# A change to a kernel

A Trainium2 kernel in raw Bass. Each change is traced through the code before it is run; then its result is given, and at the end why.

## The inputs

From the reference program:

~~~python
D_MODEL = 1024
BATCH = 1
SEQ = 256
DEPTH = 1
POOL_WINDOWS = (2, 4, 8, 16)
POOL_GROUPS = len(POOL_WINDOWS)
POOL_WIDTH = D_MODEL // 2
POOL_GROUP_DIM = POOL_WIDTH // POOL_GROUPS
ATTN_HEADS = 8
HEAD_DIM = 64
ATTN_WIDTH = ATTN_HEADS * HEAD_DIM
MOBA_BLOCK = 256
MOBA_TOPK = 3
MOBA_Q_CHUNK = 64
ROPE_THETA = 500000.0
ROT_DIM = HEAD_DIM // 4
N_BRANCHES = 2
IN_PROJ_WIDTH = POOL_WIDTH + 3 * ATTN_WIDTH + N_BRANCHES * D_MODEL
PEER_HEADS = 8
PEER_NKEYS = 128
PEER_EXPERTS = PEER_NKEYS * PEER_NKEYS
PEER_QDIM = 256
PEER_HALF = PEER_QDIM // 2
PEER_TOPK = 16
PEER_TOKEN_CHUNK = 128
EPS = 1e-6
NEG = -1e30
CHUNK = 64
N_HEADS_A = 8
N_HEADS_B = 8
D_A = N_HEADS_A * HEAD_DIM
D_B = N_HEADS_B * HEAD_DIM
D_MIX = D_A + D_B
N_LEFT_CHUNKS = 8
BAND_CHUNKS = N_LEFT_CHUNKS + 1
REL_CLIP = 128
Q_BLOCK = 128
D_FF = 2816
CONV_WIDTH = 3
LN_EPS = 1e-5
DEEPNORM_ALPHA = (2.0 * DEPTH) ** 0.25
DEEPNORM_BETA = (8.0 * DEPTH) ** -0.25
PROJ_COLS = 3 * D_A + N_HEADS_A + 3 * D_B
def setup_inputs(seed=0):
    out = dict(first_inputs(seed))
    for name, value in second_inputs(seed + 1).items():
        if name != "x":
            out[name + "_2"] = value
    return out
def setup_inputs(seed=0):
    import zlib
    import numpy as np
    out = dict(_drawn_inputs(seed))
    spreads = {}
    factors = {'b_ada': 4.549,
     'norm_mix_g': 8.0,
     'pool_scale': 3.049,
     'norm_ffn_g': 18.483,
     'norm_final_g': 2.731,
     'b_forget_2': 37.784,
     'rel_bias_2': 3.541,
     'ln1_b_2': 2.828,
     'conv_b_2': 6.493,
     'ln2_b_2': 2.839}
    for name, (base, spread) in spreads.items():
        noise = np.random.default_rng([zlib.crc32(name.encode()), seed]).standard_normal(out[name].shape)
        drawn = base * np.exp(spread * noise) if base else spread * noise
        out[name] = __import__('jax').numpy.asarray(drawn.astype(out[name].dtype))
    for name, factor in factors.items():
        out[name] = (out[name] * factor).astype(out[name].dtype)
    return out
~~~

## The kernel

This version passes the check below. Parts that the changes do not touch are left out, as marked.

~~~python
from collections import deque
from contextlib import ExitStack
import numpy as np
import concourse.bass as bass
from concourse import mybir
F32 = mybir.dt.float32
F32R = mybir.dt.float32r
U32 = mybir.dt.uint32
ALU = mybir.AluOpType
ACT = mybir.ActivationFunctionType
AX = mybir.AxisListType
P = 128
T = 256
D = 1024
KD = D // P
SLOT = 4096
NSLOT = 6
NW = 4
HI = 8
# ... lines 20 to 37 left out
COLS_AT, COLS_N = offsets(COLS)
def chunk_table():
    first = [("ada", 0, 0), ("ada", 2, 1), ("in", 0, 4), ("ada", 1, 2), ("ada", 3, 3), ("in", 1, 0), ("in", 2, 2),
# ... lines 41 to 62 stand in the diff
EARLY_HEADS = 2
TOKEN_CHUNKS = (("in", 0), ("in", 3), ("in2", 2), ("in2", 5))
def row_buffers():
    queue, had, out = deque(FIRST_BUFS), {}, [(QUERIES_BUF, None)]
# ... lines 67 to 72 left out
ROW_BUFS = row_buffers()
# ... lines 74 to 107 left out
class Mark:
    def __init__(self, sem, step=1):
        self.sem, self.step, self.n, self.at, self.settled = sem, step, 0, {}, False
    def put(self, name):
        self.n += self.step
        assert self.at.get(name, self.n) == self.n, name
        assert self.settled == (name in self.at), name
        self.at[name] = self.n
        return self.sem, self.step
    def of(self, name):
        return self.at[name] if self.settled else 1
    def settle(self):
        self.n, self.settled = 0, True
class Engine:
    def __init__(self, e):
        self.e, self.passed = e, {}
    def wait_ge(self, mark, name):
        n = mark.of(name)
        if self.passed.get(mark.sem.name, 0) < n:
            self.passed[mark.sem.name] = n
            self.e.wait_ge(mark.sem, n)
# ... lines 129 to 131 left out
class Banks:
    def __init__(self, where):
        self.free, self.where = [(b, ()) for b in range(8)], where
    def take(self, pe, name):
        b, events = self.free.pop(0)
        self.where[name] = b
# ... lines 138 to 140 left out
    def give(self, name, mark, event, *more):
        self.free.append((self.where[name], ((mark, event), *more)))
def build(nc, x_in, c_in, consts, bands_in, bmask_in, cols, relb, rows, w_ada, w_in, w_pool, w_br, w_out, w_q, keysT, uv, w_in2, w_f2,
          w_out2, w_up, w_down, out, sums):
    with ExitStack() as ctx:
        def sb(name, shape, dt=F32):
            return ctx.enter_context(nc.sbuf_tensor(name, shape, dt))
        def sem(name):
            return ctx.enter_context(nc.semaphore(name))
        with nc.sbuf_tensor("ring_r", [P, NSLOT * SLOT], F32R) as ring_r:
            pass
        ring = sb("ring", [P, NSLOT * SLOT])
# ... lines 153 to 155 left out
        with nc.sbuf_tensor("h_r", [P, KD, T], F32R) as h_r:
            pass
        h_sb = sb("h_sb", [P, KD, T])
        with nc.sbuf_tensor("h2t_r", [P, KD, T], F32R) as h2t_r:
            pass
        h2t = sb("h2t", [P, 2, D])
        with nc.sbuf_tensor("area_r", [P, 6 * 1024], F32R) as area_r:
            pass
        area = sb("area", [P, 6 * 1024])
        with nc.sbuf_tensor("util_r", [P, 8 * 1024], F32R) as util_r:
# ... lines 166 to 170 left out
        with nc.sbuf_tensor("small_r", [P, 1024], F32R) as small_r:
# ... lines 172 to 178 left out
        ps = [ctx.enter_context(nc.psum_tensor(f"ps{i}", [P, 512], F32)) for i in range(8)]
# ... lines 180 to 188 left out
        ALL, tile = slice(0, T), [slice(0, P), slice(P, T)]
        slots = [ring[:, i * SLOT:(i + 1) * SLOT] for i in range(NW)] + [util[:, 0:SLOT], util[:, SLOT:2 * SLOT]]
        slots += [ring[:, i * SLOT:(i + 1) * SLOT] for i in (4, 5)]
        slots_r = [ring_r[:, i * SLOT:(i + 1) * SLOT] for i in range(NW)] + [util_r[:, 0:SLOT], util_r[:, SLOT:2 * SLOT]]
        sources = {"ada": w_ada, "in": w_in, "br": w_br, "out": w_out, "q": w_q, "in2": w_in2, "out2": w_out2,
                   "up": w_up, "down": w_down}
        def quarter(q):
            kind, i, slot, z = QUARTERS[q]
            if kind in ("br", "out2"):
                def part(v):
                    return v.rearrange("p (k n) -> p k n", k=4)[:, :, z * 256:(z + 1) * 256]
            elif kind == "down":
                def part(v):
                    return v.rearrange("p (k n) -> p k n", k=4)[:, z:z + 1, :]
            else:
# ... lines 204 to 210 stand in the diff
        wp = h2t[:, 0, 0:512]
        csig, crow = h2t[:, 0, :], h2t[:, 1, :]
        A3r = area_r[:, :].rearrange("p (g j t) -> p g j t", g=6, j=4)
# ... lines 214 to 230 left out
        last_rows = {s: max(n for n, (b, _) in enumerate(ROW_BUFS) if b[0] == s) for s in range(NSLOT)}
        bm = util[:, 0:3072].rearrange("p (h n) -> p h n", h=8)
        bmask = util[:, 3072:3456]
        qa, ka, qb, kb = A3[:, 0], A3[:, 1], A3[:, 2], A3[:, 3]
        va = area[:, 4096:5120].rearrange("p (s n) -> p s n", s=2)
# ... lines 236 to 253 left out
        def col(n, tt, what):
            c = 48 + 8 * tt + ("first", "sum", "squares", "part", "root", "rstd", "rstd alpha").index(what)
            return mx[:, c:c + 1]
        fz, fe, fl = small[0:8, 0:256], small[0:8, 256:512], small[0:8, 512:768]
        cum, ncum = stat[0:8, 0:256], stat[0:8, 256:512]
        hid_hi, hid_lo = three(util_r, 0, KF), three(area_r, 0, KF)
        vbuf = prob[:, :, :].rearrange("p a n -> p (a n)")[:, 0:1024].rearrange("p (a j t) -> p a j t", a=2, j=2)
# ... lines 261 to 267 stand in the diff
        spread_sums = Mark(sem("s_sums"), 16)
        stored = Mark(sem("s_stored"), 16)
        high = Mark(sem("s_high"))
        low = Mark(sem("s_low"))
        done = Mark(sem("s_pe"))
        acted = Mark(sem("s_act"))
        made = Mark(sem("s_dve"))
        marks = [*loaded, *half_loaded.values(), *once.values(), *arrived_in.values(), spread_sums, stored, high, low, done, acted, made]
        where = {}
        def bank(name):
            return ps[where.get(name, 0)]
        def pair(name):
            return bank(name)[:, :].rearrange("p (j t) -> p j t", j=2)
        def unit(kind, i, z):
            return ("quarter", QUARTER[kind, i, z + 1])
# ... lines 283 to 313 left out
        def sync(e):
            sp = Engine(e)
            def load(n):
                kind, i, slot, _ = CHUNKS[n]
                earlier = [c for c in CHUNKS[:n] if c[2] == slot]
                if N_FIRST <= n < N_FIRST + NW:
                    sp.wait_ge(done, ("rows", last_rows[slot]))
                elif (kind, i) == ("q", 1):
                    sp.wait_ge(done, ("quarter", 35))
                elif (kind, i) == ("q", 2):
                    sp.wait_ge(done, ("quarter", 39))
                elif (kind, i) == ("q", 3):
                    sp.wait_ge(made, ("merge", 3))
                elif earlier:
                    sp.wait_ge(*released(*earlier[-1][0:2]))
                src = keysT if kind == "keys" else sources[kind][i]
                e.dma_start(slots[slot][:, 0:src.shape[-1]], src).then_inc(*loaded[slot].put((kind, i)))
# ... lines 331 to 334 left out
            def load_half(kind, i, z):
                slot = SLOT_OF[kind, i]
                part = slice(2048 * z, 2048 * z + 2048)
                e.dma_start(slots[slot][:, part], sources[kind][i][:, part]).then_inc(
                    *(loaded[slot] if z else half_loaded[kind, i]).put((kind, i)))
# ... lines 340 to 343 left out
            for kind, i in (("ada", 1), ("ada", 3)):
                load_half(kind, i, 0)
                load_half(kind, i, 1)
            load_half("in", 0, 1)
# ... lines 348 to 350 left out
            sp.wait_ge(made, ("crow", 1))
            e.dma_start(wp, w_pool).then_inc(*once["wp"].put(0))
            for n in range(6, N_FIRST):
                if CHUNKS[n][0:2] == ("ada", 6):
                    sp.wait_ge(made, ("x low", 1, 7))
                    sp.wait_ge(done, ("tokens", 0, 1))
                    e.dma_start(bands, bands_in).then_inc(*once["bands"].put(0))
# ... lines 358 to 365 stand in the diff
                    e.dma_start(bmask, bmask_in).then_inc(*once["bk"].put(0))
                if CHUNKS[n][0:2] == ("up", 1):
                    sp.wait_ge(done, ("heads", 2, 7))
                    for z, name in enumerate(("g1", "b1")):
                        e.dma_start(ln1[z], rows[1 + z:2 + z, :].broadcast_to([P, D])).then_inc(*once[name].put(0))
                if CHUNKS[n][0:2] == ("up", 4):
                    sp.wait_ge(done, ("mix2", 1, 1))
                    for z, name in enumerate(("g2", "b2")):
                        e.dma_start(ln2[z], rows[3 + z:4 + z, :].broadcast_to([P, D])).then_inc(*once[name].put(0))
            for tt in range(2):
                for half in range(2):
                    sp.wait_ge(made, ("row shift", 5, tt, half))
                    e.dma_start(out[tt * P:(tt + 1) * P, HALF[half]], xt[:, tt, HALF[half]]).then_inc(
                        *stored.put((tt, half)))
            sp.wait_ge(stored, (1, 1))
        def gpsimd(e):
            pool = Engine(e)
            for n in range(256):
# ... lines 384 to 386 left out
                if had is not None:
                    pool.wait_ge(done, ("rows", had))
# ... lines 389 to 391 left out
                elif b == QUERIES_BUF:
                    pool.wait_ge(done, ("quarter", 39))
                elif b[0] == SLOT_OF["q", 0]:
                    pool.wait_ge(done, ("q", 1, 1) if b[1] else "half of q")
                else:
                    pool.wait_ge(done, {0: ("quarter", 35), 2: ("mix1", 1, 0), 1: ("mix1", 1, 1)}[b[0]])
                e.indirect_dma_start(out=row_buf[n], out_offset=None, in_=uv,
                                     in_offset=bass.IndirectOffsetOnAxis(ap=idx[:, tt, k:k + 1], axis=0)).then_inc(
                    *arrived[n].put(n))
# ... lines 401 to 406 left out
        def scalar(e):
            act = Engine(e)
            def split_high(*qs):
# ... lines 410 to 418 stand in the diff
            def copy_unit(name, dst, scale=1.0):
                act.wait_ge(done, name)
                e.activation(dst, pair(name), ACT.Copy, scale=scale).then_inc(*acted.put(name))
# ... lines 422 to 427 left out
            def turned(att, i):
# ... lines 429 to 431 left out
                e.activation(probT[:, i % 4, :], bank(("turn", att, i))[:, 0:384], ACT.Copy).then_inc(
# ... lines 433 to 435 left out
            def row_squares(n, tt):
                for half, what in enumerate(("part", "squares")):
                    act.wait_ge(made, ("rows added", n, tt, half))
                    e.activation(junk[n][:, HALF[half]], xt[:, tt, HALF[half]], ACT.Square, accum_out=col(n, tt, what)).then_inc(
                        *acted.put(("row squares", n, tt, half)))
            def row_root(n, tt):
                if n in (2, 3):
                    act.wait_ge(made, ("row part", n, tt))
                act.wait_ge(acted, ("row squares", n, tt, 1))
                act.wait_ge(once["ct"], 0)
                e.activation(col(n, tt, "root"), col(n, tt, "squares"), ACT.Sqrt,
                             bias=col(n, tt, "part") if n in (2, 3) else K("eps" if n == 1 else "eps5"), scale=1.0 / D).then_inc(*acted.put(("root", n, tt)))
            for half in range(2):
                act.wait_ge(done, ("c row", 1))
                e.activation(csig[:, HALF[half]], bank(("c row", half))[:, :], ACT.Sigmoid).then_inc(
# ... lines 451 to 459 left out
            def modulated(k):
                act.wait_ge(done, ("turned rows", 1, k // 2))
# ... lines 462 to 464 left out
            def modulated_high(k):
                act.wait_ge(acted, ("modulated", k))
                e.activation(hi_r[:, k, :], h_sb[:, k, :], ACT.Copy).then_inc(*acted.put(("x high", 1, k)))
# ... lines 468 to 476 left out
            for tt in range(2):
                act.wait_ge(done, ("tokens", 0, tt))
                e.activation(ut[:, tt, :], bank(("tokens", 0, tt))[:, :], ACT.Copy).then_inc(*acted.put(("u", tt)))
# ... lines 480 to 487 left out
            for tt in range(2):
                act.wait_ge(done, ("tokens", 3, tt))
                e.activation(vt[:, tt, :], bank(("tokens", 3, tt))[:, :], ACT.Copy).then_inc(*acted.put(("v", 3, tt)))
            act.wait_ge(made, ("ada", 6, 3))
            copy_unit(unit("in", 4, 0), gates[:, 0:2, :])
            def gate_sigmoid(z):
                act.wait_ge(acted, unit("in", 5 + 2 * z, 2))
# ... lines 495 to 556 left out
            def tile_scores(h, tt):
                act.wait_ge(done, ("scores", h, tt))
                e.activation(s_all[:, 1 - tt, 2 * h:2 * h + 2, :],
                             bank(("scores", h, tt))[:, 0:T].rearrange("p (j n) -> p j n", j=2), ACT.Copy).then_inc(
                    *acted.put(("scores", h, tt)))
            def turned_h2(tt, k0):
                act.wait_ge(done, ("h2t", tt, k0))
                e.activation(h2t[:, tt, k0 * P:(k0 + 4) * P], bank(("h2t", tt, k0))[:, :], ACT.Copy).then_inc(
                    *acted.put(("h2t", tt, k0)))
            def gate2_row(half):
                act.wait_ge(done, ("gate2", half))
                act.wait_ge(done, ("h2t", 1, 4))
                e.activation(gate2[:, HALF[half]], bank(("gate2", half))[:, :], ACT.Copy).then_inc(
                    *acted.put(("gate2", half)))
            def gain_row(half):
                act.wait_ge(done, ("gain", 1))
                e.activation(g_fin[:, HALF[half]], bank(("gain", half))[:, :], ACT.Copy).then_inc(
                    *acted.put(("gain", half)))
            def forget_high():
                act.wait_ge(once["wf"], 0)
                e.activation(wf_hi, wf[:, :].rearrange("p (k n) -> p k n", k=KD), ACT.Copy).then_inc(
# ... lines 578 to 597 left out
            def turned_high(n, dst3, tt, half):
                act.wait_ge(done, ("turned x", n, tt, half))
                e.activation(dst3[:, 4 * half:4 * half + 4, tile[tt]],
                             bank(("turned x", n, tt, half))[:, :].rearrange("p (k t) -> p k t", k=4), ACT.Copy).then_inc(
                    *acted.put(("x high", n, tt, half)))
            for i, (b0, size) in enumerate(BATCHES):
# ... lines 604 to 617 left out
                for n in range(b0, b0 + size):
                    act.wait_ge(made, ("weight", b0))
                    if n >= 8:
                        act.wait_ge(done, ("rows", n - 8))
# ... lines 622 to 636 left out
                    gate2_row((b0 - 92) // 4)
                if b0 in (104, 108):
                    gain_row((b0 - 104) // 4)
# ... lines 640 to 658 stand in the diff
                act.wait_ge(done, "own sums")
                e.activation(mx[:, 32 + 8 * tt:40 + 8 * tt], bank("own sums")[:, 8 * tt:8 * tt + 8], ACT.Copy).then_inc(
                    *acted.put(("own sums", tt)))
            def attended_high(k):
# ... lines 663 to 665 left out
                e.activation(y_hi[:, k, :], bank(("out", 2, k))[:, 0:T], ACT.Copy).then_inc(*acted.put(("y high", k)))
# ... lines 667 to 694 left out
            def hidden_high(i):
                act.wait_ge(made, ("hidden", i))
                act.wait_ge(done, ("pv", 2, 15))
                e.activation(hid_hi[:, 2 * i:2 * i + 2, :], gbuf[:, i % 2], ACT.Copy).then_inc(*acted.put(("hid high", i)))
            def tap(i, z, dst):
                act.wait_ge(done, unit("up", i, z))
                for jj in range(2):
                    f = 2 * i + jj + (KF if z else 0)
                    if i >= 2:
                        act.wait_ge(made, ("hid low", i - 2) if z else ("hidden", i - 2))
# ... lines 705 to 727 left out
            act.wait_ge(made, ("hid low", 10))
# ... lines 729 to 731 left out
        def vector(e):
            dve = Engine(e)
            def split_low(*qs):
                for q in qs:
                    w, lo, hi = quarter(q)
                    dve.wait_ge(high, q)
                    e.tensor_tensor(lo, w, hi.bitcast(F32), ALU.subtract).then_inc(*low.put(q))
            def copy_unit(name, dst):
                dve.wait_ge(done, name)
                e.tensor_copy(dst, pair(name)).then_inc(*made.put(name))
            def ada(c, js=range(4)):
# ... lines 743 to 758 left out
            def rope(name):
                x3, scratch = rope_of[name]
                for j0 in (0, 2):
                    xs, ss = x3[:, j0:j0 + 2, :], scratch[:, j0:j0 + 2, :]
# ... lines 763 to 794 left out
                e.tensor_tensor(merged[:, 2 * z:2 * z + 2, :], pair(("quarter", 32 + z)), gates[:, 2 * z:2 * z + 2, :],
                                ALU.mult).then_inc(*made.put(("gated", z)))
# ... lines 797 to 820 left out
                e.tensor_scalar(col(n, tt, "part"), col(n, tt, "part"), 1.0 / D, K("eps"), ALU.mult, ALU.add).then_inc(
                    *made.put(("row part", n, tt)))
# ... lines 823 to 843 left out
            def affine1(kh):
                four = slice(4 * kh, 4 * kh + 4)
                both = mod[:, 0:16].rearrange("p (a k) -> p a k", a=2)[:, :, four]
# ... lines 847 to 909 left out
                e.tensor_tensor(g, pair(("quarter", 36 + z)), g, ALU.mult).then_inc(*made.put(("gated", 4 + z)))
# ... lines 911 to 953 left out
            def route(tt, h0, nh, mem):
                key, four, a = ("route", tt, h0), [P, nh, 16, 16], 256 * nh
# ... lines 956 to 980 left out
                for z, pos in ((0, hi), (1, lo)):
# ... lines 982 to 989 left out
                    dve.wait_ge(made, (*key, "pick", z))
                    e.tensor_reduce(ex[z][:, 0:nh, :], hot[:, 0:nh], AX.X, ALU.add).then_inc(
                        *made.put((*key, "picked", z)))
                dve.wait_ge(made, (*key, "picked", 1))
                e.scalar_tensor_tensor(ex[0][:, 0:nh, :], ex[0][:, 0:nh, :], 128.0, ex[1][:, 0:nh, :], ALU.mult,
                                       ALU.add).then_inc(*made.put((*key, "expert")))
                dve.wait_ge(made, (*key, "expert"))
# ... lines 997 to 1004 left out
                e.tensor_reduce(mx[:, 32:32 + nh], g3, AX.X, ALU.add).then_inc(*made.put((*key, "total")))
                dve.wait_ge(made, (*key, "total"))
                e.reciprocal(mx[:, 40:40 + nh], mx[:, 32:32 + nh]).then_inc(*made.put((*key, "share")))
                dve.wait_ge(made, (*key, "share"))
# ... lines 1009 to 1023 left out
            def row_gain(tt, half):
                dve.wait_ge(made, ("rows added", 3, tt, half))
# ... lines 1026 to 1032 left out
            def turned_low(n, hi3, lo3, tt, half):
                dve.wait_ge(acted, ("x high", n, tt, half))
# ... lines 1035 to 1038 left out
            for i, (b0, size) in enumerate(BATCHES):
                tt, k0 = divmod(b0, 128)
                if b0 == 124:
                    dve.wait_ge(acted, "wf high")
                    e.tensor_tensor(wf_lo, wf[:, :].rearrange("p (k n) -> p k n", k=KD), wf_hi.bitcast(F32),
                                    ALU.subtract).then_inc(*made.put("wf low"))
# ... lines 1045 to 1057 left out
                for n in range(b0, b0 + size):
                    u = row_buf[n][:, 0:D]
                    dve.wait_ge(arrived[n], n)
# ... lines 1061 to 1067 left out
                e.tensor_tensor(ga, ga, gw[:, tt, k0:k0 + size], ALU.mult).then_inc(*made.put(("weight", b0)))
            rows_added(3, 1)
            row_gain(1, 0)
# ... lines 1071 to 1082 stand in the diff
            e.scalar_tensor_tensor(fe, fz, -1.0, fz, ALU.mult, ALU.min).then_inc(*made.put("fe"))
            dve.wait_ge(acted, "f log")
            e.scalar_tensor_tensor(fl, fz, 0.0, fe, ALU.min, ALU.subtract).then_inc(*made.put("fl"))
            dve.wait_ge(made, "fl")
            e.tensor_tensor_scan(cum, ones[0:8, 0:1].broadcast_to([8, T]), fl, 0.0, ALU.mult, ALU.add).then_inc(
# ... lines 1088 to 1099 stand in the diff
                    dve.wait_ge(spread_sums, "in")
                    e.scalar_tensor_tensor(mask_of(2, h)[:, cols_of[tt]], sums_of[:, h, 0:P + P * tt],
                                           mx[:, 32 + 8 * tt + h:33 + 8 * tt + h], K("cmask")[:, cols_of[tt]], ALU.add,
# ... lines 1103 to 1105 left out
            for s in range(10):
                if s == 6:
                    for tt in range(2):
                        dve.wait_ge(done, ("tokens", 5, tt))
                        e.tensor_copy(vb[:, tt, :], bank(("tokens", 5, tt))[:, :]).then_inc(*made.put(("v", 5, tt)))
# ... lines 1111 to 1130 left out
            def row_mean(n, tt, name, *ready):
                for event in ready:
                    dve.wait_ge(*event)
                for half in range(2):
# ... lines 1135 to 1137 left out
                    e.tensor_tensor_reduce(xt[:, tt, HALF[half]], xt[:, tt, HALF[half]], bank((name, tt, half))[:, :], 1.0,
                                           col(n, tt, "first") if half else 0.0, ALU.add, ALU.add,
                                           col(n, tt, "sum" if half else "first")).then_inc(
# ... lines 1141 to 1176 left out
            def hidden_low(i):
                dve.wait_ge(acted, ("hid high", i))
                e.tensor_tensor(hid_lo[:, 2 * i:2 * i + 2, :], gbuf[:, i % 2], hid_hi[:, 2 * i:2 * i + 2, :].bitcast(F32),
                                ALU.subtract).then_inc(*made.put(("hid low", i)))
# ... lines 1181 to 1215 left out
            dve.wait_ge(done, unit("up", 10, 2))
# ... lines 1217 to 1220 left out
        def tensor(e):
            pe = Engine(e)
            banks = Banks(where)
            def group(name):
                return ps[banks.take(pe, name)]
            def wait_low(q):
                pe.wait_ge(low, q)
# ... lines 1228 to 1230 left out
            def columns(kind, i, z, x, x_ready, freed, emptied=None):
                name = unit(kind, i, z)
                o = group(name)
                for jj in range(2):
                    q = QUARTER[kind, i, z + jj]
                    wait_low(q)
                    for k in range(KD):
                        for event in x_ready(k):
                            pe.wait_ge(made, event)
                        for n, (w, r) in enumerate(passes(q, x)):
                            ins = e.matmul(o[:, jj * T:(jj + 1) * T], w[:, k, :], r[:, k, :], start=(k == 0 and n == 0),
# ... lines 1242 to 1258 stand in the diff
                            pe.wait_ge(made, event)
                        for n, (w, r) in enumerate(((wh, x[0]), (wh, x[1]), (wl, x[0]))):
                            ins = e.matmul(o, r[:, k, tt * P:(tt + 1) * P], w[:, k, :, :], start=(k == 0 and n == 0),
                                           stop=(k == KD - 1 and n == 2))
                    if tt == 0 and z == 0:
                        ins.then_inc(*done.put(("quarter", q)))
                    elif z == 0:
                        ins.then_inc(*done.put(("quarter", q + 1)))
# ... lines 1267 to 1273 stand in the diff
                for j0 in (0, 2):
                    o = group(("rope", name, j0))
                    for jj in range(2):
                        ins = e.matmul(o[:, jj * T:(jj + 1) * T], K("rot"), x3[:, j0 + jj, :], start=True, stop=True)
                    ins.then_inc(*done.put(("rope", name, j0)))
                    banks.give(("rope", name, j0), made, ("sin", name, j0))
            def pair_scores(att, i):
                q3, k3, _, _, h = head_of(att, i)
                j = h // 2
                o = [group(("heads", att, i + a)) for a in range(2)]
# ... lines 1284 to 1311 left out
            def turned_rows(tt):
                pe.wait_ge(made, ("row diagonal", 1, tt))
                for j in range(4):
# ... lines 1315 to 1319 left out
                    ins.then_inc(*done.put(("turned rows", tt, j)))
# ... lines 1321 to 1342 left out
            xs = hi_r, lo_r
            mixer = [group(("tokens", 0, tt)) for tt in range(2)]
            w = slots[SLOT_OF["in", 0]].rearrange("p (k n) -> p k n", k=KD)
            for k0 in (0, 4):
                pe.wait_ge(loaded[SLOT_OF["in", 0]] if k0 else half_loaded["in", 0], ("in", 0))
                for tt in range(2):
# ... lines 1349 to 1351 left out
                    if k0 == 4:
                        ins.then_inc(*done.put(("tokens", 0, tt)))
# ... lines 1354 to 1539 left out
            def turned_x(n, tt):
                pe.wait_ge(made, ("row diagonal", n, tt))
                for half in range(2):
                    pe.wait_ge(made, ("row gain", 3, tt, half) if n == 3 else ("row gain", 4, tt))
                    if n == 3:
                        group(("turned x", n, tt, half))
                    o = ps[where["turned x", n, tt, half]]
                    for k in range(4):
                        c = 512 * half + k * P
                        ins = e.matmul(o[:, k * P:(k + 1) * P], xg[n][:, tt, c:c + P], by_rstd[tt], start=(n == 3),
                                       stop=(n == 3 or k == 3))
                    ins.then_inc(*done.put(("turned x", n, tt, half)))
                    banks.give(("turned x", n, tt, half), made, ("x low", n, tt, half))
            for n in range(256):
# ... lines 1554 to 1559 left out
                pe.wait_ge(arrived[n], n)
# ... lines 1561 to 1565 left out
                ins.then_inc(*done.put(("rows", n)))
# ... lines 1567 to 1577 left out
                if n in (82, 84):
                    turned_h2(1, 2 * (n - 82))
                if n in (88, 90):
# ... lines 1581 to 1589 stand in the diff
            for k in range(KD):
                for n, (w, r) in enumerate(((wf_hi, hi_r), (wf_hi, lo_r), (wf_lo, hi_r))):
                    ins = e.matmul(o[0:8, 0:T], w[:, k, :], r[:, k, :], start=(k == 0 and n == 0),
                                   stop=(k == KD - 1 and n == 2))
            ins.then_inc(*done.put("forget"))
            banks.give("forget", made, "fz")
# ... lines 1596 to 1610 stand in the diff
                for k in ks:
                    pe.wait_ge(made, ("y", 2, 4 * c + k))
                    for n, (to, w, y) in enumerate(((o2, wh, y_hi), (o2, wh, y_lo), (o, wl, y_hi))):
                        ins = e.matmul(to, y[:, 4 * c + k, tile[tt]], w[:, k], start=(c == 0 and k == 0 and n == 0),
                                       stop=(c == 1 and k == 3 and n == 2))
                if (c, ks[-1]) == (1, 3):
                    ins.then_inc(*done.put(("mix2", tt, half)))
                    banks.give(("mix2", tt, half), made, ("row sum", 4, tt, half))
                elif ks[-1] == 3:
                    ins.then_inc(*done.put(("out2", c, half, tt)))
            pe.wait_ge(acted, unit("in2", 0, 2))
            pe.wait_ge(acted, unit("in2", 1, 0))
# ... lines 1623 to 1628 left out
            pe.wait_ge(made, unit("in2", 1, 2))
            for s in range(9):
                if s in (4, 6):
                    pe.wait_ge(acted, unit(*beside2[s - 4]))
                    pe.wait_ge(made, unit(*beside2[s - 3]))
# ... lines 1634 to 1672 left out
            def down(k, tt, halves):
                q = QUARTER["down", k // 4, k % 4]
                _, wl, wh = quarter(q)
                wait_low(q)
                pe.wait_ge(made, ("hid low", k // 2))
# ... lines 1678 to 1682 left out
            for k in range(KF - 6):
                down(k, 0, (0, 1))
                down(k, 1, (0, 1)).then_inc(*done.put(("quarter", QUARTER["down", k // 4, k % 4])))
# ... lines 1686 to 1712 left out
    def put(name, v):
        a, b = CONST_AT[name]
        c[:, a:b] = v
# ... lines 1716 to 1752 left out
def chunks(w, width):
    k, n = w.shape[0] // P, w.shape[1] // width
    return np.ascontiguousarray(w.reshape(k, P, n, width).transpose(2, 1, 0, 3)).reshape(n, P, k * width)
def lay_out(i):
# ... lines 1757 to 1772 left out
    a["relb"] = np.ascontiguousarray(
        np.concatenate([full[:, 0:P, 0:P], full[:, P:T, :]], axis=2).transpose(1, 0, 2)).reshape(P, 8 * 384)
    a["w_ada"] = i["w_ada"][0].T.reshape(12, 4, P, D).transpose(0, 2, 1, 3).reshape(12, P, 4 * D)
    a["c"] = i["c"]
    a["w_in"] = chunks(i["w_in"][0], 512)
    a["w_pool"] = np.ascontiguousarray(i["pool_w"][0].transpose(1, 0, 2)).reshape(P, 512)
    a["w_br"] = np.concatenate([chunks(i["w_branch_pool"][0], D), chunks(i["w_branch_attn"][0], D)], axis=0)
    a["w_out"] = chunks(i["w_out"][0], 512)
    a["w_q"] = chunks(i["peer_wq"][0], 512)
    a["keysT"] = np.ascontiguousarray(i["peer_sub_keys"][0].transpose(3, 0, 1, 2)).reshape(P, 16 * P)
    a["uv"] = np.concatenate([i["peer_u"][0], i["peer_v"][0]], axis=1)
    w2 = i["w_in_2"][0]
    q, k = w2[:, 1544:2056], w2[:, 2056:2568]
    a["w_in2"] = chunks(np.concatenate([w2[:, 0:1536], q[:, 0:256], k[:, 0:256], q[:, 256:512], k[:, 256:512], w2[:, 2568:3080]],
                                       axis=1), 512)
    a["w_f2"] = chunks(np.ascontiguousarray(w2[:, 1536:1544]), 8)[0]
    a["w_out2"] = np.concatenate([chunks(i["w_out_2"][0][0:512], D), chunks(i["w_out_2"][0][512:], D)], axis=0)
    up = i["w_up_2"][0]
    a["w_up"] = chunks(np.concatenate([up[:, 0:FF].reshape(D, 11, 256), up[:, FF:].reshape(D, 11, 256)],
                                      axis=2).reshape(D, 2 * FF), 512)
    down = np.concatenate([i["w_down_2"][0].reshape(KF, P, D), np.zeros((2, P, D), np.float32)])
    a["w_down"] = np.ascontiguousarray(down.reshape(6, 4, P, D).transpose(0, 2, 1, 3)).reshape(6, P, 4 * D)
    a["rows"] = np.stack([i["norm_final_g"], i["ln1_g_2"][0], i["ln1_b_2"][0], i["ln2_g_2"][0], i["ln2_b_2"][0]])
    return {n: np.ascontiguousarray(v) for n, v in a.items()}
NAMES = ["x", "c", "consts", "bands", "bmask", "cols", "relb", "rows", "w_ada", "w_in", "w_pool", "w_br", "w_out", "w_q", "keysT", "uv", "w_in2",
# ... lines 1798 to 1812 left out
~~~

## The check

Each version is built for the chip and then run in the instruction-level simulator with its race detector on. The run must end, and the outputs must be finite and agree with the reference within bounds. A version can fail by a data race, a semaphore race, a deadlock, NaN or inf, wrong values, a read of memory that it has not written, or a refusal by the build. The simulator fills memory that was never written with NaN and refuses most reads of bytes that still belong to an earlier tile. The race detector takes semaphore waits and drains, with what follows from them, as order. Queue order serves between TensorE's matmuls and transposes, except in the row-tile case below; on another engine it does not order a compute instruction's write after an earlier compute instruction's read, whatever the distance. It also counts as data races, when nothing orders them, two engines on one PSUM bank and 32-partition quadrant, reads included; two matmuls from different row tiles of one tiling mode into one bank and quadrant; and two Pool instructions in which different Q7 cores both read or both write the same 16 partitions, the cores being counted from each operand's start partition. A wait on an engine's compute instruction covers its earlier compute instructions. Most reads of SBUF or PSUM bytes last written under another tensor's name are refused, padding included.

## Change 1, to the kernel above

~~~diff
--- before.py
+++ after.py
@@ -41,22 +41,26 @@
              ("in", 3, 3), ("ada", 4, 1), ("ada", 6, 4), ("in", 4, 0), ("ada", 5, 1), ("in", 5, 2), ("ada", 7, 1),
              ("in", 6, 3), ("ada", 8, 1), ("br", 0, 0), ("in", 7, 2), ("ada", 9, 1), ("ada", 10, 1), ("br", 1, 3),
              ("out", 0, 2), ("ada", 11, 1), ("keys", 0, 0), ("q", 1, 6), ("out", 1, 1), ("q", 0, 3), ("q", 2, 7), ("q", 3, 4)]
-    then = ([("in2", i) for i in range(6)] + [("out2", 0), ("out2", 1)]
+    then = ([("in2", i) for i in (2, 0, 1, 3, 4, 5)] + [("out2", 0), ("out2", 1)]
             + [("up", i) for i in range(11)] + [("down", i) for i in range(6)])
-    chunks = first + [(kind, i, slot) for (kind, i), slot in zip(then, [1, 0, 3, 2] * 6 + [1])]
+    chunks = first + [(kind, i, slot) for (kind, i), slot in zip(then, [3, 0, 2, 1] * 6 + [3])]
     quarters = {"ada": 0, "in": 4, "br": 4, "out": 4, "keys": 0, "q": 0, "in2": 4, "out2": 4, "up": 4, "down": 4}
     return [(kind, i, slot, 2 if (kind, i) == ("down", 5) else quarters[kind])
             for kind, i, slot in chunks], len(first)
 CHUNKS, N_FIRST = chunk_table()
 USED = ("ada", "in", "br", "out", "keys", "q", "in2", "out2", "up", "down")
-QUARTERS = [(kind, i, slot, z) for kind, i, slot, nq in sorted(CHUNKS, key=lambda c: (USED.index(c[0]), c[1])) for z in range(nq)]
+QUARTERS = [(kind, i, slot, z) for kind, i, slot, nq in sorted(
+    CHUNKS, key=lambda c: (USED.index(c[0]), -1 if c[0:2] == ("in2", 2) else c[1])) for z in range(nq)]
 QUARTER = {(kind, i, z): q for q, (kind, i, _, z) in enumerate(QUARTERS)}
 SLOT_OF = {(kind, i): slot for kind, i, slot, _ in CHUNKS}
-Q2 = QUARTER["in2", 0, 0]
+Q2 = QUARTER["in2", 2, 0]
+def high_place(q):
+    return (q + (HI // 2 if q >= Q2 else 0)) % HI
 FIRST_BUFS = ((0, 1), (2, 0), (2, 1), (1, 0), (1, 1), (3, 0), (3, 1))
 QUERIES_BUF = (NSLOT, 0)
 LATER_BUFS = {26: ((4, 0), 3), 27: ((4, 1), 3), 58: ((5, 0), 5), 59: ((5, 1), 5), 93: ((0, 0), 7)}
-BATCHES = [(n, 2) for n in range(0, 96, 2)] + [(n, 4) for n in range(96, 248, 4)] + [(n, 1) for n in range(248, 256)]
+BATCHES = ([(n, 2) for n in range(0, 96, 2)] + [(n, 4) for n in range(96, 232, 4)] + [(n, 2) for n in range(232, 248, 2)]
+           + [(n, 1) for n in range(248, 256)])
 ROUTES = [(0, h, 1) for h in range(8)] + [(1, h, 2) for h in (0, 2, 4, 6)]
 ROUTE_STEPS = 16
 STEPS_AHEAD = 22
@@ -204,7 +208,7 @@
                 def part(v):
                     return v.rearrange("p (k n) -> p k n", k=KD)[:, :, z * P:(z + 1) * P]
             w, lo = part(slots[slot]), part(slots_r[slot])
-            a = NW * SLOT + (q % HI) * 1024
+            a = NW * SLOT + high_place(q) * 1024
             hi = ring_r[:, a:a + w.shape[1] * w.shape[2]].rearrange("p (k n) -> p k n", k=w.shape[1])
             return w, lo, hi
         hi_r, lo_r = three(util_r, 4096, KD), three(util_r, 6144, KD)
@@ -261,7 +265,7 @@
         gbuf = probT[:, :, :].rearrange("p a n -> p (a n)")[:, 0:1024].rearrange("p (a j t) -> p a j t", a=2, j=2)
         cw, cb = C("cw"), C("cb")
         loaded = [Mark(sem(f"s_chunk{i}"), 16) for i in range(NW + 4)]
-        half_loaded = {n: Mark(sem(f"s_half{n[0]}{n[1]}"), 16) for n in (("ada", 0), ("ada", 2), ("in", 0), ("ada", 1), ("ada", 3))}
+        half_loaded = {n: Mark(sem(f"s_half{n[0]}{n[1]}"), 16) for n in (("ada", 0), ("ada", 2), ("in", 0), ("ada", 1), ("ada", 3), ("in2", 2))}
         once = {n: Mark(sem("s_" + n), 16) for n in ("ct", "ct2", "cl", "x", "c", "bands", "wp", "wf", "rb", "bk", "gf", "g1", "b1", "g2", "b2")}
         arrived_in = {b: Mark(sem(f"s_rows{b[0]}{b[1]}"), 16) for b in bufs}
         arrived = [arrived_in[b] for b, _ in ROW_BUFS]
@@ -358,8 +362,12 @@
                 load(n)
             sp.wait_ge(done, ("h2t", 1, 4))
             e.dma_start(g_fin[0:1, :], rows[0:1, :]).then_inc(*once["gf"].put(0))
+            sp.wait_ge(done, ("rows", last_rows[SLOT_OF["in2", 2]]))
+            sp.wait_ge(arrived[254], 254)
+            for z in range(2):
+                load_half("in2", 2, z)
             sp.wait_ge(arrived[255], 255)
-            for n in range(N_FIRST, len(CHUNKS)):
+            for n in range(N_FIRST + 1, len(CHUNKS)):
                 load(n)
                 if CHUNKS[n][0:2] == ("in2", 3):
                     e.dma_start(util[:, 0:3072], relb).then_inc(*once["rb"].put(0))
@@ -410,9 +418,9 @@
                 for q in qs:
                     kind, i, slot, _ = QUARTERS[q]
                     w, _, hi = quarter(q)
-                    act.wait_ge(loaded[slot], (kind, i))
+                    act.wait_ge(half_loaded[kind, i] if q in (Q2, Q2 + 1) else loaded[slot], (kind, i))
                     if Q2 <= q < Q2 + HI:
-                        act.wait_ge(done, ("rows", last_rows[NW + q % HI // 4]))
+                        act.wait_ge(done, ("rows", last_rows[NW + high_place(q) // 4]))
                     elif q >= HI and QUARTERS[q - HI][0:2] != ("in", 0):
                         act.wait_ge(done, quarter_read(q - HI))
                     e.activation(hi, w, ACT.Copy).then_inc(*high.put(q))
@@ -640,19 +648,20 @@
                 if b0 == 112:
                     forget_high()
             sqrt_table(45)
+            split_high(Q2, Q2 + 1)
             row_squares(3, 1)
             row_root(3, 1)
-            split_high(Q2, Q2 + 1)
+            split_high(Q2 + 2, Q2 + 3)
             for half in range(2):
                 turned_high(3, hi_r, 1, half)
-            split_high(*range(Q2 + 2, Q2 + 8))
+            split_high(*range(Q2 + 4, Q2 + 10))
+            copy_unit(unit("in2", 0, 0), qa[:, 0:2, :], -0.125)
             act.wait_ge(made, "fe")
             e.activation(fe, fe, ACT.Exp).then_inc(*acted.put("f exp"))
             act.wait_ge(acted, "f exp")
             e.activation(fe, fe, ACT.Ln, bias=K("one")[0:8, :]).then_inc(*acted.put("f log"))
-            for z in (0, 2):
-                copy_unit(unit("in2", 0, z), qa[:, z:z + 2, :], -0.125)
-                split_high(Q2 + 8 + z, Q2 + 9 + z)
+            split_high(Q2 + 10, Q2 + 11)
+            copy_unit(unit("in2", 0, 2), qa[:, 2:4, :], -0.125)
             copy_unit(unit("in2", 1, 0), ka[:, 0:2, :])
             split_high(*range(Q2 + 12, Q2 + 16))
             for tt in range(2):
@@ -1071,12 +1080,16 @@
             row_part(3, 1)
             row_gain(1, 1)
             row_diagonal(3, 1)
-            split_low(Q2)
+            split_low(Q2, Q2 + 1)
             for half in range(2):
                 turned_low(3, hi_r, lo_r, 1, half)
-            split_low(*range(Q2 + 1, Q2 + 4))
+            split_low(Q2 + 2, Q2 + 3)
             x3_again(1)
             split_low(*range(Q2 + 4, Q2 + 8))
+            for tt in range(2):
+                dve.wait_ge(done, ("tokens", 2, tt))
+                e.tensor_copy(va[:, tt, :], bank(("tokens", 2, tt))[:, :]).then_inc(*made.put(("v", 2, tt)))
+            split_low(Q2 + 8, Q2 + 9)
             dve.wait_ge(done, "forget")
             e.tensor_scalar(fz, bank("forget")[0:8, 0:T], C("bf")[0:8, :], None, ALU.add).then_inc(*made.put("fz"))
             dve.wait_ge(made, "fz")
@@ -1088,12 +1101,9 @@
                 *made.put("cum"))
             dve.wait_ge(made, "cum")
             e.tensor_scalar(ncum, cum, -1.0, None, ALU.mult).then_inc(*made.put("ncum"))
-            split_low(*range(Q2 + 8, Q2 + 12))
+            split_low(Q2 + 10, Q2 + 11)
+            split_low(*range(Q2 + 12, Q2 + 16))
             copy_unit(unit("in2", 1, 2), ka[:, 2:4, :])
-            split_low(*range(Q2 + 12, Q2 + 16))
-            for tt in range(2):
-                dve.wait_ge(done, ("tokens", 2, tt))
-                e.tensor_copy(va[:, tt, :], bank(("tokens", 2, tt))[:, :]).then_inc(*made.put(("v", 2, tt)))
             def head_mask(h):
                 for tt in range(2):
                     dve.wait_ge(acted, ("own sums", 1))
@@ -1242,17 +1252,17 @@
                                            stop=(k == KD - 1 and n == 2))
                     ins.then_inc(*done.put(("quarter", q)))
                 banks.give(name, freed, emptied or name)
-            def tokens(kind, i, z, x, x_ready):
+            def tokens(kind, i, z, x, x_ready, tiles=range(2)):
                 if z == 0:
-                    group(("tokens", i, 0))
-                    group(("tokens", i, 1))
+                    for tt in tiles:
+                        group(("tokens", i, tt))
                 q = QUARTER[kind, i, z]
-                a = NW * SLOT + (q % HI) * 1024
+                a = NW * SLOT + high_place(q) * 1024
                 wh = ring_r[:, a:a + 2048].rearrange("p (q k n) -> p k q n", q=2, k=KD)
                 wl = slots_r[SLOT_OF[kind, i]].rearrange("p (k q n) -> p k q n", k=KD, q=4)[:, :, z:z + 2, :]
                 wait_low(q)
                 wait_low(q + 1)
-                for tt in range(2):
+                for tt in tiles:
                     o = ps[where["tokens", i, tt]][:, z * P:(z + 2) * P].rearrange("p (q n) -> p q n", q=2)
                     for k in range(KD):
                         for event in x_ready(k):
@@ -1267,7 +1277,7 @@
                     else:
                         ins.then_inc(*done.put(("tokens", i, tt)))
                 if z == 2:
-                    for tt in range(2):
+                    for tt in tiles:
                         banks.give(("tokens", i, tt), acted if kind == "in" else made, ("v", i, tt))
             def rope(name):
                 x3, _ = rope_of[name]
@@ -1581,9 +1591,39 @@
                     gate2_row((n - 88) // 2)
                 if n in (96, 98):
                     gain_row((n - 96) // 2)
-            turned_x(3, 1)
             def both(k):
                 return [("x low", 3, 0, k // 4), ("x low", 3, 1, k // 4)]
+            def first_values(z, part):
+                q = QUARTER["in2", 2, z]
+                if (z, part) == (0, 0):
+                    group(("tokens", 2, 0))
+                a = NW * SLOT + high_place(q) * 1024
+                wh = ring_r[:, a:a + 2048].rearrange("p (q k n) -> p k q n", q=2, k=KD)
+                wl = slots_r[SLOT_OF["in2", 2]].rearrange("p (k q n) -> p k q n", k=KD, q=4)[:, :, z:z + 2, :]
+                if part == 0:
+                    for half in range(2):
+                        pe.wait_ge(made, ("x low", 3, 0, half))
+                    pe.wait_ge(high, q)
+                    pe.wait_ge(high, q + 1)
+                else:
+                    wait_low(q)
+                    wait_low(q + 1)
+                o = ps[where["tokens", 2, 0]][:, z * P:(z + 2) * P].rearrange("p (q n) -> p q n", q=2)
+                for k in range(KD):
+                    for n, (w, r) in enumerate(((wh, xs[0]), (wh, xs[1])) if part == 0 else ((wl, xs[0]),)):
+                        ins = e.matmul(o, r[:, k, 0:P], w[:, k, :, :], start=(k == 0 and n == 0 and part == 0),
+                                       stop=(k == KD - 1 and part == 1))
+                if part == 1:
+                    ins.then_inc(*done.put(("tokens", 2, 0) if z else ("quarter", q)))
+                if (z, part) == (2, 1):
+                    banks.give(("tokens", 2, 0), made, ("v", 2, 0))
+            first_values(0, 0)
+            turned_x(3, 1)
+            first_values(2, 0)
+            first_values(0, 1)
+            tokens("in2", 2, 0, xs, both, (1,))
+            first_values(2, 1)
+            tokens("in2", 2, 2, xs, both, (1,))
             columns("in2", 0, 0, xs, both, acted)
             o = group("forget")
             pe.wait_ge(made, "wf low")
@@ -1596,15 +1636,13 @@
             columns("in2", 0, 2, xs, both, acted)
             columns("in2", 1, 0, xs, both, acted)
             columns("in2", 1, 2, xs, both, made)
-            tokens("in2", 2, 0, xs, both)
-            tokens("in2", 2, 2, xs, both)
             def out2(c, half, tt, ks):
                 if (c, ks[0]) == (0, 0):
                     group(("mix2", tt, half))
                 o = ps[where["mix2", tt, half]][:, :]
                 o2 = o.rearrange("p (q n) -> p q n", q=2)
                 q = QUARTER["out2", c, 2 * half]
-                a = NW * SLOT + (q % HI) * 1024
+                a = NW * SLOT + high_place(q) * 1024
                 wh = ring_r[:, a:a + 2048].rearrange("p (q k n) -> p k q n", q=2, k=4)
                 wl = slots_r[SLOT_OF["out2", c]].rearrange("p (k n) -> p k n", k=4)[:, :, HALF[half]]
                 wait_low(q + 1)
~~~

### Trace

1. Hunks in order.
- Chunk table: in2 order becomes 2,0,1,3,4,5, with ring slots 3,0,2,1 repeating. `QUARTERS` sorts in2 2 first, `high_place` shifts high-part places by 4 from Q2 on, and `BATCHES` splits 232..247 into pairs.
- `quarter`: the address of the high part uses `high_place`.
- `half_loaded`: new mark and semaphore for ("in2", 2).
- sync: in2 2 is loaded by two `load_half` calls after the last rows of slot 3 and `arrived[254]`. The loop then starts at N_FIRST + 1.
- scalar `split_high`: Q2 and Q2+1 wait on `half_loaded`; the last rows are looked up by place.
- scalar and vector order: splits, copies of in2 0 and the value copies to `va` move.
- tensor `tokens`: a `tiles` argument.
- tensor: new `first_values`, interleaved around `turned_x(3, 1)`; old in2 2 calls removed; `out2` uses `high_place`.

2. Numbers. "in" has 8 chunks × 4 = quarters 0..31, "br" 32..39, "out" 40..47, so Q2 = 48. `high_place(48)` = 52 % 8 = 4, `high_place(51)` = 7, `high_place(52)` = 0, `high_place(56)` = 4. In2 2 has its high parts in ring slot 5, and in2 0 in slot 4. A 2048-wide `wh` begins at place 4 or 6 for in2 2 and at an even place in general, so it never runs past place 7. `HI // 2` is added throughout from Q2, so from Q2 + 8 on q and q-8 still share a place. For Q2..Q2+7 the wait is on `last_rows[NW + high_place(q) // 4]`: slot 5 for 48..51 and slot 4 for 52..55. The high-part addressing agrees.

3. Does every in2 chunk keep its load? The loop skips N_FIRST only, which is in2 2, and the two halves replace it. in2 0, 1 and 3 fall in N_FIRST+1..N_FIRST+3 and wait for the last rows of slots 0, 2 and 1. `load_half` is preceded by `sp.wait_ge(done, ("rows", last_rows[SLOT_OF["in2", 2]]))`, for slot 3. The overwrite is therefore ordered after the readers of the rows. The first half puts `half_loaded["in2", 2]`, the second `loaded[3]`. Each mark has one increment of 16 here, so no count is shared.

4. Which bytes does each half bring? `part = slice(2048 * z, 2048 * z + 2048)`. The DRAM layout is `chunks(..., 512)`, transposed to (n, P, k, width), so a row is k-major: element offset = 512·k + column. Half 0 is k = 0..3 over all 512 columns; half 1 is k = 4..7. The earlier tokens of in 0 use it so: `for k0 in (0, 4)` waits for `loaded` only when k0 is 4. The diff does not touch `lay_out`.

5. Which bytes does the split of Q2 read? `quarter` gives `v.rearrange("p (k n) -> p k n", k=KD)[:, :, z * P:(z + 1) * P]`, all eight k. For z = 0 that is offsets 0..127, 512..639, 1024.., 1536.., then 2048..2175, 2560.., 3072.., 3584..3711. The last four runs belong to half 1. The new wait is `act.wait_ge(half_loaded[kind, i] if q in (Q2, Q2 + 1) else loaded[slot], (kind, i))`, followed by one activation over the whole of `w`. Nothing in it asks for the second DMA.

6. Could another wait order the second half before that activation? The only other wait in the branch is `done` for the last rows of slot 5. That is a TensorE event on gathered rows; sync issues the second half after its own waits, and no TensorE rows event depends on its landing. `split_high(Q2, Q2 + 1)` stands directly after `sqrt_table(45)`, before `split_high(Q2 + 2, Q2 + 3)`, the first that waits for `loaded[3]` under in2 2. The Trainium skill's page "DMA: Bandwidth & Descriptors" says that only the full semaphore count means that a DMA's data has all landed, and that queue order does not replace that; here even the earlier DMA is the one waited for. So a DMA write of ring slot 3, elements 2048..4095, and a ScalarE read of k = 4..7 are unordered. This is a data race for both Q2 and Q2+1.

7. Is the low split better? It waits for `high` of q, which follows the activation and not the DMA. `lo` is the same slot bytes viewed as `ring_r`, so the DVE write at k = 4..7 is also unordered against the second DMA. The same hole is reached from another engine.

8. PSUM order of `first_values`. Group ("tokens", 2, 0) is one bank. `first_values(0, 0)` starts columns 0..255 with `start` at k = 0 and leaves the sum open. `first_values(2, 0)` writes columns 256..511 with `start=(k == 0 and n == 0 and part == 0)` true. The Trainium skill's page "PSUM — Partial Sum Buffer" says `first_mm` clears written-bits over the whole 2 KiB bank in the quadrants written. Columns 0..255 now have clear bits. `first_values(0, 1)` adds `wl` with start false, so its first matmul at k = 0 overwrites the partial sum of the high passes there. On a chip the values of tile 0, columns 0..255, keep only the low product: finite and grossly wrong. `first_values(2, 1)` overwrites no partial sum, since no start falls in the bank between.

9. `tokens(..., (1,))`: z = 0 reaches `elif z == 0` and puts ("quarter", q + 1), while `first_values(0, 1)` puts ("quarter", q). z = 2 puts ("tokens", 2, 1). Each name has one put. The start at z = 2 comes after z = 0 of tile 1 is complete, so no open sum is lost there.

10. Is there a cycle? ACT splits up to Q2+9, needing Q2 and Q2+1 read by TensorE. TensorE reads them after `low` of Q2, Q2+1, then needs Q2+2, Q2+3, all split before. DVE copies `va` after tokens of in2 2, then does split_low Q2+8, Q2+9. The forget chain needs in2 0 0 and `wf low`, both earlier; ACT waits for "fe" only after Q2+9 is split. No cycle appears. `released` and `quarter_read` are left out.

11. Weighing. Two faults stand on printed lines. The race of step 6 lies at the first split of in2 2, holds on every schedule for the detector, and comes earlier than the overwritten partial sum of step 8. The forecast is a data race first, between the second half load of in2 2 and the ScalarE split.

Verdict before the run: it fails with a data race (chance of passing: 3 in 100).

### Result

The version failed with a data race.

~~~text
RaceCondition: Single-core race (core 0)
READ(ring) without proper synchronization with prior op WRITE(ring) that updates s_chunk3 to 96, but this READ only waited on s_chunk3 >= 80. The prior op is SDMA packets on HWDGE queue of SP (qSPDynamicHW) engines 0,1,2,3,4,5,6,7,8,9,10,11,12,13,14,15 (#44 on engine 0).
Prior Instruction I-121 :  SP DMACopy out=[dt.float32@ring_set+14336:[[24576, 128], [1, 2048]]] in=[dt.float32@in_w_in2_set+1050624:[[4096, 128], [1, 2048]]] queue=qSPDynamicHW mode=Copy oob_is_err=True cce_op=AluOpType.bypass single_packet=False ant_dge_precooked=True  update:S[s_chunk3]+=16
Current Instruction I-2272 : ACT Activation wait:S[s_pe]>=375 out=[dt.float32r@ring_r_set+20480:[[24576, 128], [1, 1024]]] in=[dt.float32@ring_set+12288:[[24576, 128], [512, 8], [1, 128]], 0, 1, 0] func=ActivationFunctionType.Copy  update:S[s_high]++1
~~~

## Trying a fix

Steps 4 to 6 found it: I-121 is the second `load_half`, writing from 14336 and raising s_chunk3 to 96; I-2272 reads eight k from 12288 with only 80 waited. Halves by column cure it. For step 8's cleared PSUM bits, the interleaved sums of `first_values` here get one `start` and one `stop` in their bank.

~~~diff
--- before.py
+++ after.py
@@ -366,5 +366,9 @@
             sp.wait_ge(arrived[254], 254)
             for z in range(2):
-                load_half("in2", 2, z)
+                part = slice(256 * z, 256 * z + 256)
+                to = slots[SLOT_OF["in2", 2]].rearrange("p (k n) -> p k n", k=KD)[:, :, part]
+                src = sources["in2"][2][:, :].rearrange("p (k n) -> p k n", k=KD)[:, :, part]
+                e.dma_start(to, src).then_inc(
+                    *(loaded[SLOT_OF["in2", 2]] if z else half_loaded["in2", 2]).put(("in2", 2)))
             sp.wait_ge(arrived[255], 255)
             for n in range(N_FIRST + 1, len(CHUNKS)):
@@ -1612,6 +1616,6 @@
                 for k in range(KD):
                     for n, (w, r) in enumerate(((wh, xs[0]), (wh, xs[1])) if part == 0 else ((wl, xs[0]),)):
-                        ins = e.matmul(o, r[:, k, 0:P], w[:, k, :, :], start=(k == 0 and n == 0 and part == 0),
-                                       stop=(k == KD - 1 and part == 1))
+                        ins = e.matmul(o, r[:, k, 0:P], w[:, k, :, :], start=(k == 0 and n == 0 and part == 0 and z == 0),
+                                       stop=(k == KD - 1 and part == 1 and z == 2))
                 if part == 1:
                     ins.then_inc(*done.put(("tokens", 2, 0) if z else ("quarter", q)))
~~~

The first DMA now brings columns 0 to 255 of all eight k, exactly what Q2 and Q2+1 read and rewrite; the second brings the columns of Q2+2 and Q2+3, which wait for `loaded`. Both marks keep one increment of 16. The single `start` leaves columns 256 to 511 with clear bits, so their first product overwrites. The remaining risk is the moved copies into `qa` and `va` against left-out readers, and the left-out `quarter_read`. Chance of passing: 72 in 100.

The patched version passed the check.

The run confirms that the two edits together pass; it was not run on a chip, and no run tested the `start` and `stop` edit alone. The patch cures the race: each half now brings the columns that its splits read, and the early split stays. It gives up the long contiguous run per partition, 2048 elements, for eight runs of 256. No run shows whether the check needs the moved `stop`; the page on PSUM gives `last_mm` no effect on hardware.

## Why change 1 failed

The rule that decides the case comes from the Trainium skill's page "DMA: Bandwidth & Descriptors": only the full semaphore count means that all of a DMA's data has landed, and here only the earlier DMA's count was waited for. Before the change every split of in2 2 waited for `loaded`, raised by one DMA of the whole slot. A chip could be harmed too, since the split could take stale bytes for k = 4..7; not run on a chip.

The trace in hindsight. The forecast was right. Step 5 decided it, by setting the runs from 2048 on against the half that was waited for; step 6 closed the other possible orders. One detail of step 10 does not hold: TensorE does not read the high parts of Q2 and Q2+1 only after `low`. `first_values(0, 0)` reads them after `high` alone, and `first_values(2, 0)` asks for the high parts of Q2+2 and Q2+3 before `first_values(0, 1)` waits for `low` of Q2 and Q2+1.

Step 7's DVE access was not reported separately; the run had stopped at the ScalarE read. Step 8's second fault was not run in isolation, but the code and the page on PSUM support it. The patched version does not have it: `start` now also needs `z == 0`.

Step 10's finding of no cycle rests partly on `released` and `quarter_read`, which are left out, and the failing run does not settle it. The patched version does: its patch changes no wait and no order of instructions, and it ran to the end.

To carry over. When a load is split and a consumer is moved to wait for the first part only, write out the consumer's strided runs and check that each lies in that part. When matmul groups in one PSUM bank and 32-partition quadrant are interleaved, check also that no later `start` falls while another group's sum has still to be added to.
